# A change to a kernel

A Trainium2 kernel in raw Bass. Each change is traced through the code before it is run; then its result is given, and at the end why.

## The inputs

From the reference program:

~~~python
D_MODEL = 1024
BATCH = 1
SEQ = 256
DEPTH = 2
HEAD_DIM = 64
A_WIDTH = D_MODEL // 2
A_HEADS = A_WIDTH // HEAD_DIM
CHUNK = 128
B_WIDTH = D_MODEL // 2
CONV_WIDTH = 31
IN_WIDTH = 2 * A_WIDTH + 2 * B_WIDTH
ATTN_HEADS = D_MODEL // HEAD_DIM
DILATED_PATTERNS = ((128, 1), (512, 4), (2048, 16))
BLOCK = 128
ROPE_THETA = 10000.0
D_FF = 2816
FFN_CONV_WIDTH = 3
EPS = 1e-6
NEG = -1e30
DEPTH_2 = 1
N_BRANCH = 3
BRANCH_WIDTH = 512
SSM_HEADS = 8
SSM_HEAD_DIM = 64
SSM_INNER = 512
SSM_GROUPS = 2
SSM_STATE = 128
SSM_CONV = 4
SSD_CHUNK = 128
SSM_XBC = SSM_INNER + 2 * SSM_GROUPS * SSM_STATE
SB_HEADS = 4
SB_HEAD_DIM = 128
SB_INNER = 512
SB_BLOCK = 128
GDN_HEADS = 4
GDN_HEAD_DIM = 128
GDN_INNER = 512
GDN_CONV = 4
GDN_CHUNK = 64
MOE_GROUPS = 4
EXPERTS_PER_GROUP = 8
N_EXPERTS = 32
MOE_TOP_K = 2
EXPERT_FF = 512
MOE_BLOCK = 128
IN_SPLITS = (SSM_INNER, SSM_XBC, SSM_HEADS, 3 * SB_INNER, 3 * GDN_INNER, GDN_HEADS, GDN_HEADS, GDN_INNER, N_BRANCH * D_MODEL)
def setup_inputs(seed=0):
    out = dict(first_inputs(seed))
    for name, value in second_inputs(seed + 1).items():
        if name != "x":
            out[name + "_2"] = value
    return out
def setup_inputs(seed=0):
    import zlib
    import numpy as np
    out = dict(_drawn_inputs(seed))
    spreads = {}
    factors = {'even_b_in': 2.859,
     'even_v_ln_g': 6.631,
     'even_v_ln_b': 7.511,
     'even_b_s': 4.526,
     'even_conv_ln_g': 4.176,
     'even_conv_ln_b': 5.17,
     'odd_norm_g': 6.122,
     'ffn_norm_g': 2.906,
     'ffn_conv_b': 2.672,
     'norm_mix_2': 7.35,
     'norm_ffn_2': 6.083,
     'ssm_conv_b_2': 32.589,
     'ssm_d_2': 64.0,
     'ssm_norm_2': 29.573,
     'sb_q_norm_2': 8.0,
     'sb_k_norm_2': 8.0,
     'gdn_norm_2': 8.0,
     'b_group_2': 64.0,
     'b_router_2': 8.0}
    for name, (base, spread) in spreads.items():
        noise = np.random.default_rng([zlib.crc32(name.encode()), seed]).standard_normal(out[name].shape)
        drawn = base * np.exp(spread * noise) if base else spread * noise
        out[name] = jnp.asarray(drawn.astype(out[name].dtype))
    for name, factor in factors.items():
        out[name] = (out[name] * factor).astype(out[name].dtype)
    return out
~~~

## The kernel

This version passes the check below. Parts that the changes do not touch are left out, as marked.

~~~python
from contextlib import ExitStack
import numpy as np
import concourse.bass as bass
from concourse import mybir
F32 = mybir.dt.float32
F32R = mybir.dt.float32r
I32 = mybir.dt.int32
ALU = mybir.AluOpType
ACT = mybir.ActivationFunctionType
AX = mybir.AxisListType.X
ds = bass.ds
P = 128
T = 256
NT = T // P
D = 1024
KD = D // P
HALF = 512
KH = HALF // P
CONV = 31
FF = 2816
KF = FF // P
HEADS = 16
HD = 64
EPS = 1e-6
NEG = -1e30
RING = 4
ADA = 24
ARING = 3
E = 32
EG = 4
# ... lines 31 to 34 left out
LN_PANELS = 16
OUT0 = LN_PANELS
QKV1 = OUT0 + KD + 3 * KF
OUT1 = QKV1 + 3 * KD
BLOCK2 = OUT1 + KD + 3 * KF
PANELS = BLOCK2 + 40 + 36 + KD
def is_split(n):
    return OUT0 <= n < BLOCK2
# ... lines 43 to 50 stand in the diff
             ("ffn_cb", 2 * 44), ("final_norm", 8), ("c", 8), ("b_ada", 48), ("norm_mix", 8), ("norm_ffn", 8),
             ("ssm_cw", 32), ("ssm_cb", 8), ("ssm_norm", 4), ("ssm_d", 4), ("sb_qn", 1), ("sb_kn", 1),
             ("gdn_cw", 48), ("gdn_norm", 1)]
    at, out = 0, {}
# ... lines 55 to 58 left out
def const_arrays():
# ... lines 60 to 90 left out
    for n in range(6):
        b = 1 << n
        low = (j // (2 * b) == t // (2 * b)) & (j // b % 2 == 1) & (t // b % 2 == 0)
        if n == 0:
# ... lines 95 to 103 stand in the diff
    def __call__(self, sem, k=1):
        self.n[sem.name] = self.n.get(sem.name, 0) + k
        return self.now(sem)
    def now(self, sem):
        return self.n.get(sem.name, 0)
class Arena:
    def __init__(self, tensor, size):
        self.t, self.at, self.size = tensor, 0, size
    def take(self, n):
        self.at += n
        assert self.at <= self.size, self.at
        return self.t[:, self.at - n:self.at]
def program(nc, A, out):
    cols, ncols = col_layout()
    consts = const_arrays()
    ctx = ExitStack()
    with ctx:
        def sb(name, shape, dt=F32):
            return ctx.enter_context(nc.sbuf_tensor(name, shape, dt))
        def sem(name):
            return ctx.enter_context(nc.semaphore(name))
        x = sb("x", [P, KD, T])
        h = sb("h", [P, KD, T])
        sq = sb("sq", [P, KD, T])
        rs = sb("rs", [P, 4, T])
        cat = sb("cat", [P, KD, T])
        ring = sb("ring", [P, RING, D])
        colp = sb("colp", [P, ncols])
        nconst = sum(v.shape[1] for v in consts.values())
        cst = sb("cst", [P, nconst])
        rows = sb("rows", [P, NROWS])
# ... lines 135 to 139 left out
        K, at = {}, 0
        for name, v in consts.items():
            K[name] = cst[:, at:at + v.shape[1]]
            at += v.shape[1]
# ... lines 144 to 152 stand in the diff
            aring = sb1("aring", [P, ARING, 2 * D])
# ... lines 154 to 160 stand in the diff
            sgf = sb1("sgf", [P, 2, T])
        arena_t = sb("arena", [P, ARENA])
        lin = [ctx.enter_context(nc.psum_tensor(f"lin{b}", [P, 512], F32)) for b in range(4)]
        stat = ctx.enter_context(nc.psum_tensor("stat", [P, 4, T], F32))
        mixp = ctx.enter_context(nc.psum_tensor("mixp", [P, 4, T], F32))
        consts_loaded = sem("consts_loaded")
        extra_loaded = sem("extra_loaded")
        panel_loaded = [sem(f"panel_loaded{b}") for b in range(RING)]
        panel_done = sem("panel_done")
        w_hi_ready = sem("w_hi_ready")
        w_split = sem("w_split")
        w_split_pool = sem("w_split_pool")
        r_split = sem("r_split")
        bank_free = [sem(f"bank_free{b}") for b in range(4)]
        sq_ready = sem("sq_ready")
        sums_ready = sem("sums_ready")
        ln_done = sem("ln_done")
        rs_ready = sem("rs_ready")
        mean_ready = sem("mean_ready")
        centred = sem("centred")
        h_ready = sem("h_ready")
        dve_step = sem("dve_step")
        act_step = sem("act_step")
        tap0_done = sem("tap0_done")
# ... lines 185 to 190 stand in the diff
        mixed_ready = sem("mixed_ready")
        ya_ready = sem("ya_ready")
        yb_normed = sem("yb_normed")
        yb_ready = sem("yb_ready")
# ... lines 195 to 211 left out
        mod_read = sem("mod_read")
# ... lines 213 to 245 left out
        S2.at = mark
# ... lines 247 to 271 left out
        class Panels:
            def __init__(self, eng):
                self.eng, self.n, self.free = eng, 0, [0] * 4
            def done(self, j=0, it=None, per=RING):
                self.eng.wait_ge(panel_done, self.n + j + 1 if it is None else it * per + (self.n + j + 1))
                return (self.n + j) % RING
            def taken(self, j, it=None, per=1):
                b = (self.n + j) % RING
                v = self.free[b] + j // RING + 1
                self.eng.wait_ge(bank_free[b], v if it is None else it * per + v)
            def advance(self, k):
                for _ in range(k):
                    self.free[self.n % RING] += 1
                    self.n += 1
            def advance_down(self):
                self.n += KF
                self.free = [f + 1 for f in self.free]
            def settled(self):
# ... lines 290 to 299 stand in the diff
        v0 = a.take(KH * T).rearrange("p (k t) -> p k t", k=KH)
        sg0 = a.take(KH * T).rearrange("p (k t) -> p k t", k=KH)
        hc0 = a.take(KH * (T + PADC)).rearrange("p (k t) -> p k t", k=KH)
        cv0 = a.take(KH * T).rearrange("p (k t) -> p k t", k=KH)
        xc0 = a.take(KH * T).rearrange("p (k t) -> p k t", k=KH)
# ... lines 305 to 310 stand in the diff
        rc1 = a.take(2 * T).rearrange("p (k t) -> p k t", k=2)
        v1 = a.take(8 * T).rearrange("p (k t) -> p k t", k=8)
        vt1 = a.take(NT * D).rearrange("p (c f) -> p c f", c=NT)
        SC = 3 * P
        s1 = a.take(4 * SC).rearrange("p (b s) -> p b s", b=4)
# ... lines 316 to 321 left out
        def statbank(n):
            return stat[:, 2 * (n % 2):2 * (n % 2) + 2, :].rearrange("p a t -> p (a t)")
        def mixbank(n):
            return mixp[:, 2 * (n % 2):2 * (n % 2) + 2, :].rearrange("p a t -> p (a t)")
# ... lines 326 to 328 left out
        def _(sp):
            seen = Seen()
            n_panels = [0]
            panels_seen = Panels(sp)
            def load_panel(j=None, it=None, per=RING):
# ... lines 334 to 341 left out
                if it is None:
                    src = A["panels"][n, :, :]
                else:
                    src = A["panels"][ds(it * per + n, 1), :, :].rearrange("o p k -> p (o k)")
# ... lines 346 to 348 left out
            def load_panels(count):
                for _ in range(count):
                    load_panel()
            def load_loop(count):
                with sp.Fori(0, count // RING) as it:
                    for j in range(RING):
                        load_panel(j, it)
                n_panels[0] += count
            sp.dma_start(x[:, :, :], A["x"]).then_inc(consts_loaded, 16)
            early = 2 + P
            sp.dma_start(cst[:, 0:early], A["consts"][:, 0:early]).then_inc(consts_loaded, 16)
            sp.dma_start(colp[:, :], A["cols"]).then_inc(consts_loaded, 16)
            def load_ada(count):
                for a in range(n_ada[0], n_ada[0] + count):
                    if a >= ARING:
                        sp.wait_ge(ada_done, a - ARING + 1)
                    sp.dma_start(aring[:, a % ARING, :], A["ada"][a, :, :]).then_inc(ada_loaded[a % ARING], 16)
                n_ada[0] += count
            n_ada = [0]
            load_panels(4)
# ... lines 369 to 382 stand in the diff
                load_loop(16)
                load_panels(4)
            load_ffn()
            load_ada(3)
            load_panels(3 * KD)
            load_panels(4)
            load_ada(5)
            load_panels(KD - 4)
            load_ffn()
            load_panels(PANELS - BLOCK2)
            panels_seen.advance(LN_PANELS + KD + 2 * KF)
# ... lines 394 to 399 left out
            def load_expert(e, s, before=None):
                if before is not None:
                    sp.wait_ge(M["C"], before)
                for part, dst in ((0, e_wg), (1, e_wu)):
                    sp.dma_start(dst[:, s, :, :].rearrange("p k f -> p (k f)"),
                                 A["experts"][e, part, :, :].rearrange("e p f -> p (e f)")).then_inc(M[f"gu_loaded{s}"], 16)
                if before is not None:
                    sp.wait_ge(M["E"], before)
# ... lines 408 to 426 left out
        def _(pe):
            seen = Seen()
# ... lines 429 to 463 left out
            def linear(rhs, count, k=KD, first=False):
                for m in range(count):
                    b = split_panel() if rhs is None else panel()
                    bank(b)
                    if rhs is None:
                        split_linear(b, first and m == 0)
                    else:
                        product(b, rhs, k, first and m == 0)
                    panels.advance(1)
# ... lines 473 to 489 left out
            def sums(src, groups, k):
                pe.wait_ge(sq_ready, seen(sq_ready))
                if seen.now(ln_done):
                    pe.wait_ge(ln_done, seen.now(ln_done))
                for g in range(groups):
                    for i in range(k):
                        mm = pe.matmul(stat[:, g, :], K["ones"], src[:, g * k + i, :], start=i == 0, stop=i == k - 1,
# ... lines 497 to 511 stand in the diff
                        bank(b, it)
                        split_linear(b)
# ... lines 514 to 519 stand in the diff
                        mm = split_matmul(downbank(m // 2)[:, (m % 2) * T:(m % 2 + 1) * T], (b, slice(m * P, (m + 1) * P)),
                                          parts, first and m % 2 == 0, last)
                    mm.then_inc(panel_done, 1)
                for k in (0, 1):
                    pe.wait_ge(act_tile, base + k + 1)
                    down(split_panel(k), slice(k, k + 1), k == 0, False)
                with pe.Fori(0, 4) as it:
                    for j in range(4):
                        pe.wait_ge(act_tile, it * 4 + (base + j + 3))
                        down(split_panel(j + 2, it), ds(it * 4 + (j + 2), 1), False, False)
                for k in range(18, KF):
                    pe.wait_ge(act_tile, base + k + 1)
                    down(split_panel(k), slice(k, k + 1), False, k == KF - 1)
                panels.advance_down()
                for b in range(4):
                    stream_sum([2 * b, 2 * b + 1])
            def modulation(bank, first, count):
                for a in range(first, first + count):
                    k = a % KD
                    pe.wait_ge(ada_loaded[a % ARING], 16 * (a // ARING + 1))
                    for q in range(4):
                        mm = pe.matmul(bank[32 * q:32 * q + 32, :], c_act[:, k:k + 1].to_broadcast([P, 32]),
                                       aring[:, a % ARING, q * 512:(q + 1) * 512], start=k == 0, stop=k == KD - 1,
                                       skip_group_check=True)
                    mm.then_inc(ada_done, 1)
            def modulation_columns(bank, chunk):
                pe.wait_ge(modrow_ready, chunk + 1)
                for i in range(4):
                    mm = pe.matmul(bank[:, 4 * i:4 * i + 4], modrow[:, i * P:(i + 1) * P], K["ident"][:, 0:P:32],
                                   start=True, stop=True, skip_group_check=True)
                mm.then_inc(mod_turned, 1)
            seen(act_tile, 2)
# ... lines 552 to 574 stand in the diff
                    mm = pe.matmul(mixp[64 * (hh % 2):64 * (hh % 2) + 64, hh // 2, c * P:(c + 1) * P],
# ... lines 576 to 590 stand in the diff
                if n >= 2:
                    pe.wait_ge(qk_ready, n - 1)
                pe.matmul(stat[:, 2 * (n % 2), :], K["swap"], qs1[:, n % 2, :], start=True, stop=True)\
# ... lines 594 to 643 left out
            modulation_columns(lin[2], 2)
            pe.wait_ge(mod_read, 3)
            project(None)
# ... lines 647 to 653 stand in the diff
                        pe.wait_ge(h_ready, seen(h_ready))
                    mm = pe.matmul(mixbank(0)[:, c * 16:(c + 1) * 16], h[:, i, c * P:(c + 1) * P], wsmall[:, i, 0:16],
                                   start=i == 0, stop=i == KD - 1, skip_group_check=True)
            mm.then_inc(ev("small_ready"), 1)
            linear(h, 8)
# ... lines 659 to 957 left out
        def _(act):
            seen = Seen()
            panels = Panels(act)
            def norm(src, tiles, groups=1, width=D):
                act.activation(sq[:, 0:tiles, :], src, ACT.Square).then_inc(sq_ready, 1)
                norm_rest(groups, width)
            next_split = [OUT0]
            def split_hi(upto):
                for n in range(next_split[0], upto):
                    next_split[0] = n + 1
                    if is_split(n):
                        act.wait_ge(panel_loaded[n % RING], 16 * (n // RING + 1))
                        act.wait_ge(panel_done, n - RING + 1)
                        act.activation(w_hi[:, n % RING, :], ring[:, n % RING, :], ACT.Copy).then_inc(w_hi_ready, 1)
            def split_hi_loop(n, it):
                act.wait_ge(panel_loaded[n % RING], it * 16 + 16 * (n // RING + 1))
                act.wait_ge(panel_done, it * RING + (n - RING + 1))
                act.activation(w_hi[:, n % RING, :], ring[:, n % RING, :], ACT.Copy).then_inc(w_hi_ready, 1)
            def stream_norm(first=False, down=False):
                for m in range(0, KD, 2 if down else 1):
                    if down:
                        act.wait_ge(bank_free[m // 2], panels.free[m // 2] + 1)
# ... lines 980 to 982 left out
                    act.activation(sq[:, m:m + n, :], x[:, m:m + n, :], ACT.Square).then_inc(sq_ready, 1)
                    if not (first or down):
                        split_hi(min(panels.n + m + 5, panels.n + KD + 2))
                if down:
                    panels.advance_down()
                elif not first:
                    panels.advance(KD)
# ... lines 990 to 1001 stand in the diff
                panels.advance(1)
                if panels.n > OUT0:
# ... lines 1004 to 1010 stand in the diff
                with act.Fori(0, KF // 2) as it:
                    for j in range(4):
                        if j % 2 == 0:
                            act.wait_ge(act_tile, it * 2 + (1 + l * KF + j // 2))
                        b = panels.done(j, it)
                        tile = j // 2 + KF * (j % 2)
                        tap0(ub[:, j, :], b, colp[:, ds(it * 2 + (w2 + tile), 1)], colp[:, ds(it * 2 + (cb + tile), 1)])
                        if j % 2 == 1:
                            panels.taken(j - 1, it)
                            act.activation(sgf[:, j // 2, :], ub[:, j - 1, :], ACT.Silu).then_inc(silu_done, 1)
                        split_hi_loop(panels.n + j + RING, it)
                panels.advance(2 * KF)
                for n in range(4, 6):
                    split_hi_loop(panels.n + n, 0)
                with act.Fori(0, 4) as it:
                    for j in range(4):
                        split_hi_loop(panels.n + 6 + j, it)
                next_split[0] = panels.n + KF
                split_hi(min(panels.n + KF + 2, BLOCK2))
            act.wait_ge(consts_loaded, 48)
            stream_norm(first=True)
            act.activation(c_act[:, :], col("c", 0, KD), ACT.Silu).then_inc(silu_done, 1)
            for j in range(4):
                take(sg0[:, j, :], ACT.Sigmoid, bias=col("b_in", 12 + j))
# ... lines 1035 to 1059 stand in the diff
                    act.wait_ge(qk_ready, n - 1)
                take(qs1[:, n % 2, :])
            for n in range(8):
                take(v1[:, n, :])
            for i in range(HEADS + 2):
                if i < HEADS:
# ... lines 1066 to 1068 left out
                    for c, (a0, a1) in enumerate(((0, P), (P, 3 * P))):
                        ins = act.activation(p1[:, i % 4, a0:a1], s1[:, i % 4, a0:a1], ACT.Exp,
                                             bias=mx1[:, 2 * i + c:2 * i + c + 1], accum_out=l1[:, 2 * i + c:2 * i + c + 1])
                    ins.then_inc(exp_ready, 1)
                if i >= 2:
# ... lines 1074 to 1077 left out
                    act.activation(pt1[:, g % 4, :], statbank(g)[:, 0:SC], ACT.Copy).then_inc(pt_copied, 1)
# ... lines 1079 to 1084 left out
            def step(ins):
                ins.then_inc(act_step, 1)
                act.wait_ge(act_step, seen(act_step))
# ... lines 1088 to 1097 left out
            for m in range(KD):
                act.wait_ge(ev("x_final"), m + 1)
                act.activation(sq[:, m, :], x[:, m, :], ACT.Square).then_inc(sq_ready, 1)
            norm_rest(1, D)
            def shifted(half):
                for k in range(KD):
                    act.wait_ge(ev("h_scaled"), half * KD + k + 1)
                    act.activation(h[:, k, :], h[:, k, :], ACT.Identity, bias=mod[:, 3 * half * KD + k:3 * half * KD + k + 1])\
# ... lines 1106 to 1112 stand in the diff
            step(act.activation(spe, spe, ACT.Exp, scale=-1.0))
            act.activation(spl, spe, ACT.Ln, bias=K["one"]).then_inc(ev("small_act"), 1)
            conv_tiles(xb, 8, lambda n: col("ssm_cw", 24 + n), lambda n: col("ssm_cb", n), ev("xb_ready"))
            act.wait_ge(ev("cums_copied"), 1)
            act.activation(mdec, mdif, ACT.Exp)
            act.activation(kdec, gdif, ACT.Exp)
            act.activation(eg, cums[:, :, 8:12], ACT.Exp).then_inc(ev("decays_ready"), 1)
# ... lines 1120 to 1122 left out
            def gates(i, first, last):
                if i != BRANCHES[0] and first == 0:
                    act.wait_ge(gated, 8 * BRANCHES.index(i))
                for j in range(first, last):
                    if j % 3:
                        b = panels.done()
                        act.activation(gates8[:, 2 * (j // 3) + j % 3 - 1, :], lin[b][:, 0:T], ACT.Tanh, scale=0.5)\
                            .then_inc(bank_free[b], 1)
# ... lines 1131 to 1195 left out
            act.activation(r_e2, r_e2, ACT.Exp).then_inc(ev("top_exp"), 1)
            act.wait_ge(M["B"], 1)
            act.activation(e_hgT_flat, statbank(1), ACT.Copy).then_inc(M["hgT"], 1)
            def moe_step(it, s):
                act.wait_ge(M["C"], it * 2 + (s + 1))
                act.wait_ge(M["hid"], it * 2 + (s + 1))
                act.activation(e_sg, mixbank(0)[:, 0:T], ACT.Silu).then_inc(M["silu"], 1)
                act.wait_ge(M["B"], it * 2 + (s + 2))
                act.activation(e_hgT_flat, statbank(1), ACT.Copy).then_inc(M["hgT"], 1)
                act.wait_ge(M["E"], it * 2 + (s + 1))
                act.activation(e_yb, statbank(1), ACT.Copy).then_inc(M["yb"], 1)
# ... lines 1207 to 1211 left out
            with act.If(more == 1):
                with act.Fori(E // 2, NE // 2) as it:
                    moe_step(it, 0)
# ... lines 1215 to 1221 stand in the diff
                                   ALU.subtract).then_inc(w_split_pool, 1)
        @block.vector
        def _(dve):
            seen = Seen()
            panels = Panels(dve)
            def link(ins):
                ins.then_inc(dve_step, 1)
                dve.wait_ge(dve_step, seen(dve_step))
            next_split = [OUT0]
            def split_lo(upto):
                for n in range(next_split[0], upto):
                    next_split[0] = n + 1
# ... lines 1234 to 1240 stand in the diff
                dve.tensor_tensor(w_lo[:, n % RING, :], ring[:, n % RING, :], w_hi[:, n % RING, :].bitcast(F32), ALU.subtract)\
                    .then_inc(w_split, 1)
            def split_stream(gain):
                dve.wait_ge(rs_ready, seen(rs_ready))
                at = {}
                for k in range(KD + 2):
# ... lines 1247 to 1250 left out
                    if 1 <= k <= KD:
                        dve.wait_ge(dve_step, at["whole", k - 1])
                        dve.tensor_copy(r_hi[:, k - 1, :], h[:, k - 1, :]).then_inc(dve_step, 1)
                        at["hi", k - 1] = seen(dve_step)
                    if k >= 2:
                        dve.wait_ge(dve_step, at["hi", k - 2])
                        dve.tensor_tensor(r_lo[:, k - 2, :], h[:, k - 2, :], r_hi[:, k - 2, :].bitcast(F32), ALU.subtract)\
                            .then_inc(h_ready, 1)
            def split_rows(tiles, src):
                link(dve.tensor_copy(r_hi[:, tiles, :], src))
                return dve.tensor_tensor(r_lo[:, tiles, :], src, r_hi[:, tiles, :].bitcast(F32), ALU.subtract)
# ... lines 1262 to 1276 left out
            def ffn(l):
# ... lines 1278 to 1280 left out
                first = cols["ffn_cw"][0] + l * 3 * 2 * KF
                base = seen.now(dve_step)
                taps = l * 2 * KF
# ... lines 1284 to 1292 left out
                with dve.Fori(0, KF // 2) as it:
                    step = base
                    for j in range(4):
# ... lines 1296 to 1298 left out
                        dve.scalar_tensor_tensor(ub[:, j, 1:T], lin[b][:, 0:T - 1], colp[:, ds(it * 2 + (tile + 2 * KF), 1)],
                                                 ub[:, j, 1:T], ALU.mult, ALU.add).then_inc(dve_step, 1)
# ... lines 1301 to 1307 left out
                        dve.scalar_tensor_tensor(ub[:, j, 2:T], lin[b][:, 0:T - 2], colp[:, ds(it * 2 + tile, 1)],
                                                 ub[:, j, 2:T], ALU.mult, ALU.add).then_inc(bank_free[b], 1)
                        if j == 2:
                            hidden_lo(it, 0, step)
                        if j % 2 == 1:
                            dve.wait_ge(silu_done, it * 2 + (1 + l * KF + j // 2 + 1))
                            panels.taken(j, it)
                            dve.tensor_tensor(sgf[:, j // 2, :], sgf[:, j // 2, :], ub[:, j, :], ALU.mult).then_inc(dve_step, 1)
                            step += 1
                    split_lo_loop(panels.n + 3 + RING, it)
                    hidden_hi(it, 1, step)
# ... lines 1319 to 1324 stand in the diff
                    for j in range(4):
                        split_lo_loop(panels.n + 6 + j, it)
                next_split[0] = panels.n + KF
                split_lo(min(panels.n + KF + 2, BLOCK2))
                dve.wait_ge(panel_done, panels.n + KF)
                for b in range(4):
# ... lines 1331 to 1341 stand in the diff
                                                                            col("b_ada", 16 * chunk, 16)))
                dve.tensor_tensor(out, bank[:, 0:16].rearrange("p (i j) -> p i j", i=4), bias, ALU.add).then_inc(mod_read, 1)
            for half in range(2):
                dve.memset(hc0[:, 2 * half:2 * half + 2, 0:PADC], 0.0).then_inc(act_tile, 1)
# ... lines 1346 to 1405 stand in the diff
            split_stream(lambda k: col("odd_norm", k))
            split_lo(panels.n + 4)
            for n in range(16):
                panels.taken(0)
                panels.advance(1)
# ... lines 1411 to 1413 left out
                dve.tensor_tensor(qk1[:, n, :], rc1[:, 0, :], rc1[:, 1, :], ALU.add).then_inc(qk_ready, 1)
# ... lines 1415 to 1423 left out
            bias = cst[:, bias_at:bias_at + SC]
# ... lines 1425 to 1718 left out
            groups, experts = r_lg[:, :, 0:EG], r_lg[:, :, EG:EG + E]
            first_max(r_goh, groups, r_best, EG)
            dve.tensor_tensor(r_ge, groups, wide(r_best, EG), ALU.subtract).then_inc(ev("route_in"), 1)
            for c in range(NT):
                v = experts[:, c, :].rearrange("p (g e) -> p g e", g=EG)
                dst = r_ml[:, c, :].rearrange("p (g e) -> p g e", g=EG)
# ... lines 1725 to 1727 left out
            for c in range(NT):
                dst = r_ml[:, c, :].rearrange("p (g e) -> p g e", g=EG)
# ... lines 1730 to 1800 left out
def kernel(**inputs):
# ... lines 1802 to 1805 left out
    def tiles(v):
# ... lines 1807 to 1820 left out
    def ffn(l):
        up = columns(g["ffn_w_up"][l]).reshape(2, KF, P, D).transpose(1, 0, 2, 3).reshape(2 * KF, P, D)
        return [up, g["ffn_w_down"][l].reshape(KF, P, D)]
    even, w_in = columns(g["even_w_in"][0]), g["w_in_2"][0]
    ada = _np.ascontiguousarray(g["w_ada_2"][0].reshape(KD, P, 3, 2 * D).transpose(2, 0, 1, 3).reshape(ADA, P, 2 * D))
# ... lines 1826 to 1829 left out
    for first, end in ((XBC0, DT0), (Z0, XBC0), (GQ0, GAB0), (SB0, GQ0), (GG0, BR0)):
# ... lines 1831 to 1834 left out
        stream.append(_np.concatenate([branch, pairs], axis=1).reshape(12, P, D))
    stream.append(columns(g["w_out_2"][0]))
    panels = _np.ascontiguousarray(_np.concatenate(stream, axis=0))
    experts = _np.ascontiguousarray(_np.stack([
        g["w_gate_2"][0].reshape(E, KD, P, HALF).transpose(0, 2, 1, 3).reshape(E, P, KD * HALF),
        g["w_up_2"][0].reshape(E, KD, P, HALF).transpose(0, 2, 1, 3).reshape(E, P, KD * HALF),
        g["w_down_2"][0].reshape(E, KH, P, D).transpose(0, 2, 1, 3).reshape(E, P, KH * D)], axis=1))
    layout, _ = col_layout()
    arrays = {
        "cols": _np.ascontiguousarray(_np.concatenate([tiles(source[k]) for k in layout], axis=1)),
# ... lines 1845 to 1856 stand in the diff
    aps = {k: nc.dram_tensor(f"in_{k}", v.shape, _mybir.dt.float32, kind="ExternalInput").ap() for k, v in arrays.items()}
    out = nc.dram_tensor("out_x", (P, KD, T), _mybir.dt.float32, kind="ExternalOutput").ap()
# ... lines 1859 to 1862 left out
~~~

## The check

Each version is built for the chip and then run in the instruction-level simulator with its race detector on. The run must end, and the outputs must be finite and agree with the reference within bounds. A version can fail by a data race, a semaphore race, a deadlock, NaN or inf, wrong values, a read of memory that it has not written, or a refusal by the build. The simulator fills memory that was never written with NaN and refuses most reads of bytes that still belong to an earlier tile. The race detector takes semaphore waits and drains, with what follows from them, as order. Queue order serves between TensorE's matmuls and transposes, except in the row-tile case below; on another engine it does not order a compute instruction's write after an earlier compute instruction's read, whatever the distance. It also counts as data races, when nothing orders them, two engines on one PSUM bank and 32-partition quadrant, reads included; two matmuls from different row tiles of one tiling mode into one bank and quadrant; and two Pool instructions in which different Q7 cores both read or both write the same 16 partitions, the cores being counted from each operand's start partition. A wait on an engine's compute instruction covers its earlier compute instructions. Most reads of SBUF or PSUM bytes last written under another tensor's name are refused, padding included.

## Change 1, to the kernel above

~~~diff
--- before.py
+++ after.py
@@ -43,8 +43,10 @@
 def splits_before(n):
     return sum(is_split(m) for m in range(n))
 POOL_SLOT = 3
-def lower_parts(n, slots):
-    return sum(is_split(m) and m % RING in slots for m in range(n))
+def on_pool(n):
+    return n % RING == POOL_SLOT or OUT0 <= n < OUT0 + RING
+def lower_parts(n, pool):
+    return sum(is_split(m) and on_pool(m) == pool for m in range(n))
 def col_layout():
     sizes = [("even_norm", 8), ("b_in", 16), ("vln_g", 4), ("vln_b", 4), ("conv_w", CONV * 4), ("conv_b", 4),
              ("cln_g", 4), ("cln_b", 4), ("odd_norm", 8), ("ffn_norm", 16), ("ffn_cw", 2 * 3 * 44),
@@ -95,9 +97,8 @@
             out["low0"] = low
         out[f"lowT{n}"] = low.T
     return {k: np.ascontiguousarray(v, dtype=np.float32) for k, v in out.items()}
-ROWS = {"b_s": (0, 1024), "b_route": (1024, 36), "dt_bias": (1060, 8), "gdn_dt_bias": (1068, 4),
-        "a_log": (1072, 8), "gdn_a_log": (1080, 4)}
-NROWS = 1084
+ROWS = {"b_route": (0, 36), "dt_bias": (36, 8), "gdn_dt_bias": (44, 4), "a_log": (48, 8), "gdn_a_log": (56, 4)}
+NROWS = 60
 class Seen:
     def __init__(self):
         self.n = {}
@@ -144,9 +145,6 @@
         def col(name, i=0, n=1):
             a = cols[name][0] + i
             return colp[:, a:a + n]
-        def row(name):
-            a, m = ROWS[name]
-            return rows[:, a:a + m]
         with ExitStack() as first_block:
             def sb1(name, shape, dt=F32, stack=first_block):
                 return stack.enter_context(nc.sbuf_tensor(name, shape, dt))
@@ -154,7 +152,7 @@
             w_hi, w_lo = sb1("w_hi", [P, RING, D], F32R), sb1("w_lo", [P, RING, D], F32R)
             r_hi, r_lo = sb1("r_hi", [P, KD, T], F32R), sb1("r_lo", [P, KD, T], F32R)
             with ExitStack() as mixers:
-                MIXERS = 14016
+                MIXERS = 14528
                 mixers_t = sb1("mixers", [P, MIXERS], stack=mixers)
             hid_hi, hid_lo = sb1("hid_hi", [P, KF, T], F32R), sb1("hid_lo", [P, KF, T], F32R)
             ub = sb1("ub", [P, 4, T])
@@ -185,6 +183,7 @@
         silu_done = sem("silu_done")
         act_tile = sem("act_tile")
         conv_step = sem("conv_step")
+        v_scaled = sem("v_scaled")
         v_normed = sem("v_normed")
         vt_ready = sem("vt_ready")
         vt_copied = sem("vt_copied")
@@ -290,10 +289,9 @@
                 for b in range(4):
                     self.eng.wait_ge(bank_free[b], self.free[b])
         def wait_split(eng, n, it=None):
-            slots = (POOL_SLOT,) if n % RING == POOL_SLOT else [s for s in range(RING) if s != POOL_SLOT]
-            event = w_split_pool if n % RING == POOL_SLOT else w_split
-            v = lower_parts(n, slots) + 1
-            eng.wait_ge(event, v if it is None else it * len(slots) + v)
+            event = w_split_pool if on_pool(n) else w_split
+            v = lower_parts(n, on_pool(n)) + 1
+            eng.wait_ge(event, v if it is None else it * (1 if on_pool(n) else RING - 1) + v)
         a = Arena(mixers_t, MIXERS)
         PADC = CONV - 1
         u0 = a.take(KH * T).rearrange("p (k t) -> p k t", k=KH)
@@ -305,6 +303,7 @@
         vt0 = a.take(NT * HALF).rearrange("p (c f) -> p c f", c=NT)
         ws0 = a.take(8 * P).rearrange("p (h t) -> p h t", h=8)
         wsm0 = a.take(8 * P).rearrange("p (h t) -> p h t", h=8)
+        bs0 = a.take(4 * P).rearrange("p (j t) -> p j t", j=4)
         a = Arena(mixers_t, MIXERS)
         qk1 = a.take(16 * T).rearrange("p (k t) -> p k t", k=16)
         qs1 = a.take(2 * T).rearrange("p (k t) -> p k t", k=2)
@@ -369,14 +368,17 @@
             sp.dma_start(cst[:, early:], A["consts"][:, early:]).then_inc(extra_loaded, 16)
             sp.dma_start(rows[:, :], A["rows"].partition_broadcast(P)).then_inc(extra_loaded, 16)
             sp.dma_start(ws0[:, :, :], A["even_w_s"]).then_inc(extra_loaded, 16)
+            sp.dma_start(bs0[:, :, :], A["b_s"]).then_inc(extra_loaded, 16)
             sp.dma_start(wsmall[:, :, :], A["w_small"]).then_inc(extra_loaded, 16)
-            for _ in range(LN_PANELS // 2 - 2):
+            for _ in range(4):
                 load_ada(1)
                 load_panels(2)
+            load_panels(4)
+            load_ada(5)
+            load_panels(4)
             load_ada(2)
-            load_panels(4)
-            load_ada(8)
             load_panels(KD - 4)
+            load_ada(5)
             def load_ffn():
                 load_loop(2 * KF)
                 load_panels(2)
@@ -497,15 +499,17 @@
                                        skip_group_check=True)
                 mm.then_inc(sums_ready, 1)
                 seen(ln_done)
-            def mean(src, n):
+            def mean(src, dst):
                 for i in range(KH):
-                    mm = pe.matmul(mixp[:, 2 * n, :], K["mean512"], src[:, i, :], start=i == 0, stop=i == KH - 1)
+                    mm = pe.matmul(dst, K["mean512"], src[:, i, :], start=i == 0, stop=i == KH - 1)
                 mm.then_inc(mean_ready, 1)
-            def ffn():
+            def ffn(chunk=None):
                 for j in range(4):
                     b = split_panel(j)
                     bank(b)
                     split_linear(b, first=j == 0)
+                if chunk is not None:
+                    modulation_columns(mixbank(1), chunk)
                 with pe.Fori(1, KF // 2) as it:
                     for j in range(4):
                         b = split_panel(j, it)
@@ -514,6 +518,8 @@
                 panels.advance(2 * KF)
                 base = seen.now(act_tile)
                 seen(act_tile, KF)
+                if chunk is not None:
+                    pe.wait_ge(mod_read, chunk + 1)
                 def down(b, k, first, last):
                     parts = [t[:, k, :].rearrange("p k t -> p (k t)") for t in (hid_hi, hid_lo)]
                     for m in range(KD):
@@ -552,23 +558,33 @@
             pe.wait_ge(consts_loaded, 48)
             for m in range(KD):
                 stream_sum([m])
-            for pair in range(8):
+            for pair in range(4):
                 linear(h, 2, first=pair == 0)
                 if pair == 0:
                     pe.wait_ge(silu_done, seen(silu_done))
                 modulation(statbank(1), pair, 1)
+            linear(h, 4)
+            v_taken = list(panels.free)
+            linear(h, 1)
+            for b in range(4):
+                pe.wait_ge(bank_free[b], v_taken[b])
+            pe.wait_ge(extra_loaded, 80)
+            mean(v0, mixp[:, 0, :])
+            linear(h, 1)
+            sums(sq, 1, KH)
+            linear(h, 2)
+            modulation(statbank(1), 4, 1)
             panels.settled()
-            pe.wait_ge(extra_loaded, 64)
-            mean(v0, 0)
-            modulation_columns(statbank(1), 0)
-            modulation(lin[1], 8, 4)
-            sums(sq, 1, KH)
-            pe.wait_ge(v_normed, 1)
-            for c in range(NT):
-                for j in range(KH):
+            pe.wait_ge(conv_step, CONV * KH)
+            mean(cv0, lin[3][:, 0:T])
+            for j in range(KH):
+                pe.wait_ge(v_normed, j + 1)
+                for c in range(NT):
                     mm = pe.transpose(mixbank(c)[:, j * P:(j + 1) * P], v0[:, j, c * P:(c + 1) * P], K["ident"])
-                mm.then_inc(vt_ready, 1)
-            modulation(lin[1], 12, 4)
+                    if j == KH - 1:
+                        mm.then_inc(vt_ready, 1)
+            modulation(statbank(1), 5, 1)
+            sums(sq[:, KH:2 * KH, :], 1, KH)
             pe.wait_ge(vt_copied, 2)
             for hh in range(8):
                 for c in range(NT):
@@ -576,15 +592,14 @@
                                    vt0[:, c, hh * HD:(hh + 1) * HD], wsm0[:, hh, :], start=True, stop=True,
                                    skip_group_check=True)
             mm.then_inc(mixed_ready, 1)
-            modulation_columns(lin[1], 1)
-            pe.wait_ge(conv_step, CONV * KH)
+            modulation(statbank(1), 6, 2)
             pe.wait_ge(ya_ready, 1)
-            mean(cv0, 1)
-            sums(sq, 1, KH)
+            modulation(mixbank(1), 8, 3)
             pe.wait_ge(r_split, 1 + KH)
-            pe.wait_ge(mod_read, 2)
             project(None)
-            ffn()
+            modulation(mixbank(1), 11, 5)
+            modulation_columns(statbank(1), 0)
+            ffn(1)
             def swap_halves(n):
                 b = (qk_first + n) % 4
                 pe.wait_ge(bank_free[b], panels.free[b])
@@ -647,7 +662,7 @@
             ffn()
             for m in range(KD):
                 stream_sum([m])
-            pe.wait_ge(extra_loaded, 64)
+            pe.wait_ge(extra_loaded, 80)
             for c in range(NT):
                 for i in range(KD):
                     if c == 0:
@@ -990,12 +1005,12 @@
                 norm_rest(1, D)
                 if not first:
                     split_hi(panels.n + 4)
-            def norm_rest(groups, width):
+            def norm_rest(groups, width, at=0):
                 act.wait_ge(sums_ready, seen(sums_ready))
-                act.activation(rs[:, 0:groups, :], stat[:, 0:groups, :], ACT.Ln, bias=K["eps"], scale=1.0 / width)\
+                act.activation(rs[:, at:at + groups, :], stat[:, 0:groups, :], ACT.Ln, bias=K["eps"], scale=1.0 / width)\
                     .then_inc(ln_done, 1)
                 act.wait_ge(ln_done, seen(ln_done))
-                act.activation(rs[:, 0:groups, :], rs[:, 0:groups, :], ACT.Exp, scale=-0.5).then_inc(rs_ready, 1)
+                act.activation(rs[:, at:at + groups, :], rs[:, at:at + groups, :], ACT.Exp, scale=-0.5).then_inc(rs_ready, 1)
             def take(dst, func=ACT.Copy, **kw):
                 b = panels.done()
                 act.activation(dst, lin[b][:, 0:T], func, **kw).then_inc(bank_free[b], 1)
@@ -1004,7 +1019,9 @@
                     split_hi(panels.n + RING)
             def tap0(dst, b, w, bias):
                 act.activation(dst, lin[b][:, 0:T], ACT.Identity, bias=bias, scale=w).then_inc(tap0_done, 1)
-            def ffn(l):
+            def ffn(l, first=None):
+                if first is not None:
+                    first()
                 w2 = cols["ffn_cw"][0] + (l * 3 + 2) * 2 * KF
                 cb = cols["ffn_cb"][0] + l * 2 * KF
                 act.activation(sgf[:, 0, 0:1], K["one"], ACT.Silu)
@@ -1035,25 +1052,39 @@
                 panels.advance(1)
             for j in range(4):
                 take(v0[:, j, :], ACT.Gelu_apprx_tanh, bias=col("b_in", 4 + j))
-            for j in range(4):
+            def gelu_u(j):
                 take(u0[:, j, :], ACT.Gelu_apprx_tanh, bias=col("b_in", j))
             def modulation_row(bank, chunk):
                 act.wait_ge(ada_done, 8 * (chunk + 1))
                 if chunk:
                     act.wait_ge(mod_turned, chunk)
                 act.activation(modrow[:, :], bank, ACT.Copy).then_inc(modrow_ready, 1)
-            modulation_row(statbank(1), 0)
-            act.wait_ge(centred, 1)
-            norm(xc0, KH, width=HALF)
+            def squares(k, n):
+                act.wait_ge(centred, n)
+                act.activation(sq[:, k:k + KH, :], (xc0, sg0)[n - 1], ACT.Square).then_inc(sq_ready, 1)
+            gelu_u(0)
+            squares(0, 1)
+            gelu_u(1)
+            norm_rest(1, HALF)
+            gelu_u(2)
+            split_hi(OUT0 + 2)
+            gelu_u(3)
+            for j in range(KH):
+                act.wait_ge(v_scaled, j + 1)
+                act.activation(v0[:, j, :], v0[:, j, :], ACT.Identity, bias=col("vln_b", j)).then_inc(v_normed, 1)
+            squares(KH, 2)
+            norm_rest(1, HALF, 1)
             split_hi(OUT0 + 4)
-            modulation_row(lin[1][:, :], 1)
-            act.wait_ge(centred, 2)
-            norm(xc0, KH, width=HALF)
+            act.wait_ge(ya_ready, 1)
+            act.activation(r_hi[:, 0:KH, :], cat[:, 0:KH, :], ACT.Copy).then_inc(yb_ready, 1)
             act.wait_ge(yb_normed, 1)
             for j in range(KH):
-                act.activation(cat[:, KH + j, :], cv0[:, j, :], ACT.Silu, bias=col("cln_b", j)).then_inc(yb_ready, 1)
+                act.activation(cat[:, KH + j, :], cv0[:, j, :], ACT.Silu, bias=col("cln_b", j)).then_inc(act_step, 1)
+                act.wait_ge(act_step, seen(act_step))
+                act.activation(r_hi[:, KH + j, :], cat[:, KH + j, :], ACT.Copy).then_inc(yb_ready, 1)
+            modulation_row(statbank(1), 0)
             stream_norm()
-            ffn(0)
+            ffn(0, lambda: modulation_row(mixbank(1), 1))
             stream_norm(down=True)
             for n in range(16):
                 if n >= 2:
@@ -1106,7 +1137,7 @@
                         .then_inc(h_ready, 1)
             shifted(0)
             act.wait_ge(ev("small_in"), 1)
-            act.wait_ge(extra_loaded, 64)
+            act.wait_ge(extra_loaded, 80)
             act.activation(ea, rows[:, ROWS["a_log"][0]:ROWS["a_log"][0] + 12], ACT.Exp)
             act.activation(beta_in, beta_in, ACT.Exp, scale=-1.0)
             step(act.activation(spe, spin, ACT.Abs))
@@ -1215,7 +1246,11 @@
                     moe_step(it, 1)
         @block.gpsimd
         def _(pool):
-            first = OUT0 + (POOL_SLOT - OUT0) % RING
+            for n in range(OUT0, OUT0 + RING):
+                pool.wait_ge(w_hi_ready, splits_before(n) + 1)
+                pool.tensor_tensor(w_lo[:, n % RING, :], ring[:, n % RING, :], w_hi[:, n % RING, :].bitcast(F32),
+                                   ALU.subtract).then_inc(w_split_pool, 1)
+            first = OUT0 + RING + (POOL_SLOT - OUT0) % RING
             with pool.Fori(0, (BLOCK2 - first + RING - 1) // RING) as it:
                 pool.wait_ge(w_hi_ready, it * RING + (splits_before(first) + 1))
                 pool.tensor_tensor(w_lo[:, POOL_SLOT, :], ring[:, POOL_SLOT, :], w_hi[:, POOL_SLOT, :].bitcast(F32),
@@ -1234,7 +1269,7 @@
                     if is_split(n):
                         split_lo_loop(n)
             def split_lo_loop(n, it=None):
-                if n % RING == POOL_SLOT:
+                if on_pool(n):
                     return
                 v = splits_before(n) + 1
                 dve.wait_ge(w_hi_ready, v if it is None else it * RING + v)
@@ -1319,6 +1354,9 @@
                     hidden_lo(it, 1, step + 1)
                 seen(dve_step, 4 * KF)
                 panels.advance(2 * KF)
+                if l == 0:
+                    modulations(statbank(1), 0)
+                    modulations(mixbank(1), 1)
                 for n in range(4, 6):
                     split_lo_loop(panels.n + n)
                 with dve.Fori(0, 4) as it:
@@ -1331,11 +1369,6 @@
                     dve.tensor_tensor(x[:, 2 * b:2 * b + 2, :], x[:, 2 * b:2 * b + 2, :],
                                       downbank(b).rearrange("p (m t) -> p m t", m=2), ALU.add).then_inc(bank_free[b], 1)
                 panels.advance_down()
-            def centre(src, n):
-                dve.wait_ge(mean_ready, n + 1)
-                dve.tensor_tensor(xc0, src, mixp[:, 2 * n:2 * n + 1, :].broadcast_to([P, KH, T]), ALU.subtract)\
-                    .then_inc(centred, 1)
-                dve.wait_ge(centred, n + 1)
             def modulations(bank, chunk):
                 dve.wait_ge(mod_turned, chunk + 1)
                 out, bias = (ap.rearrange("p (j i) -> p i j", j=4) for ap in (mod[:, 16 * chunk:16 * chunk + 16],
@@ -1346,60 +1379,70 @@
             dve.wait_ge(act_tile, 2)
             dve.wait_ge(consts_loaded, 48)
             scale_stream(lambda k: col("even_norm", k), h_ready)
-            for j in range(KH):
+            taps, last = [0] * KH, [0] * KH
+            def gate_tile(j):
                 panels.taken(0)
                 b = panels.done(1)
                 dve.scalar_tensor_tensor(hc0[:, j, PADC:], lin[b][:, 0:T], col("b_in", 8 + j), sg0[:, j, :], ALU.add, ALU.mult)\
                     .then_inc(bank_free[b], 1)
                 panels.advance(2)
-            panels.advance(8)
-            for b in (1, 3):
-                dve.wait_ge(bank_free[b], 2)
-            for j in range(KH):
-                dve.tensor_scalar(cv0[:, j, :], hc0[:, j, 0:T], col("conv_w", j), col("conv_b", j), ALU.mult, ALU.add)\
-                    .then_inc(conv_step, 1)
-            with dve.Fori(1, CONV) as tap:
-                for j in range(KH):
-                    dve.wait_ge(conv_step, tap * KH + (j - 3))
-                    dve.scalar_tensor_tensor(cv0[:, j, :], hc0[:, j, ds(tap, T)], colp[:, ds(tap * KH + (cols["conv_w"][0] + j), 1)],
-                                             cv0[:, j, :], ALU.mult, ALU.add).then_inc(conv_step, 1)
-            dve.wait_ge(extra_loaded, 64)
+                dve.wait_ge(bank_free[b], panels.free[b])
+            def convolve(tiles, rounds):
+                for _ in range(rounds):
+                    for j in tiles:
+                        tap, w = taps[j], col("conv_w", taps[j] * KH + j)
+                        if tap == 0:
+                            ins = dve.tensor_scalar(cv0[:, j, :], hc0[:, j, 0:T], w, col("conv_b", j), ALU.mult, ALU.add)
+                        else:
+                            dve.wait_ge(conv_step, last[j])
+                            ins = dve.scalar_tensor_tensor(cv0[:, j, :], hc0[:, j, tap:tap + T], w, cv0[:, j, :], ALU.mult, ALU.add)
+                        ins.then_inc(conv_step, 1)
+                        taps[j], last[j] = tap + 1, seen(conv_step)
+            def centre(dst, src, mean, n):
+                dve.wait_ge(mean_ready, n)
+                dve.tensor_tensor(dst, src, mean.unsqueeze(1).broadcast_to([P, KH, T]), ALU.subtract).then_inc(centred, 1)
+                dve.wait_ge(centred, n)
+            gate_tile(0)
+            convolve((0,), 16)
+            dve.wait_ge(extra_loaded, 80)
             link(dve.tensor_tensor(wsm0, ws0, K["upto"].unsqueeze(1).broadcast_to([P, 8, P]), ALU.mult))
+            gate_tile(1)
+            convolve((0, 1), 9)
+            gate_tile(2)
+            convolve((0, 1, 2), 6)
+            gate_tile(3)
+            convolve((1, 2, 3), 16)
+            panels.advance(4)
             panels.settled()
-            centre(v0, 0)
+            centre(xc0, v0, mixp[:, 0, :], 1)
+            convolve((2, 3), 9)
+            convolve((3,), 6)
+            panels.advance(4)
             dve.wait_ge(rs_ready, seen(rs_ready))
             for j in range(KH):
-                ins = dve.scalar_tensor_tensor(v0[:, j, :], xc0[:, j, :], col("vln_g", j), rs[:, 0, :], ALU.mult, ALU.mult)
-            link(ins)
-            for j in range(KH):
-                ins = dve.tensor_scalar(v0[:, j, :], v0[:, j, :], col("vln_b", j), None, ALU.add)
-            ins.then_inc(v_normed, 1)
+                dve.scalar_tensor_tensor(v0[:, j, :], xc0[:, j, :], col("vln_g", j), rs[:, 0, :], ALU.mult, ALU.mult)\
+                    .then_inc(v_scaled, 1)
+            dve.wait_ge(conv_step, CONV * KH)
+            centre(sg0, cv0, lin[3][:, 0:T], 2)
             for c in range(NT):
                 dve.wait_ge(vt_ready, c + 1)
                 dve.tensor_copy(vt0[:, c, :], mixbank(c)).then_inc(vt_copied, 1)
-            split_lo(OUT0 + 4)
             dve.wait_ge(mixed_ready, 1)
-            bs = row("b_s").rearrange("p (j two t) -> p j two t", two=2, t=P)
-            for half in range(2):
-                for c in range(NT):
-                    o = 64 * half
-                    ins = dve.tensor_tensor(xc0[o:o + 64, :, c * P:(c + 1) * P], mixp[o:o + 64, :, c * P:(c + 1) * P],
-                                            bs[o:o + 64, :, half, :], ALU.add)
+            panels.settled()
+            for c in range(NT):
+                s = slice(c * P, (c + 1) * P)
+                ins = dve.tensor_tensor(xc0[:, :, s], mixp[:, :, s], bs0, ALU.add)
             link(ins)
             dve.tensor_tensor(cat[:, 0:KH, :], xc0, u0, ALU.mult).then_inc(ya_ready, 1)
-            dve.wait_ge(ya_ready, 1)
-            split_rows(slice(0, KH), cat[:, 0:KH, :]).then_inc(r_split, 1)
-            modulations(statbank(1), 0)
-            modulations(lin[1], 1)
-            dve.wait_ge(conv_step, CONV * KH)
-            centre(cv0, 1)
             dve.wait_ge(rs_ready, seen(rs_ready))
             for j in range(KH):
-                ins = dve.scalar_tensor_tensor(cv0[:, j, :], xc0[:, j, :], col("cln_g", j), rs[:, 0, :], ALU.mult, ALU.mult)
+                ins = dve.scalar_tensor_tensor(cv0[:, j, :], sg0[:, j, :], col("cln_g", j), rs[:, 1, :], ALU.mult, ALU.mult)
             ins.then_inc(yb_normed, 1)
-            for j in range(KH):
+            for j in range(1 + KH):
+                tiles = slice(0, KH) if j == 0 else slice(KH + j - 1, KH + j)
                 dve.wait_ge(yb_ready, j + 1)
-                split_rows(slice(KH + j, KH + j + 1), cat[:, KH + j:KH + j + 1, :]).then_inc(r_split, 1)
+                dve.tensor_tensor(r_lo[:, tiles, :], cat[:, tiles, :], r_hi[:, tiles, :].bitcast(F32), ALU.subtract)\
+                    .then_inc(r_split, 1)
             residual(8)
             ffn(0)
             panels.settled()
@@ -1845,12 +1888,13 @@
         "x": _np.ascontiguousarray(g["x"][0].T.reshape(KD, P, T).transpose(1, 0, 2)),
         "consts": _np.concatenate(list(const_arrays().values()), axis=1),
         "rows": _np.concatenate([v.reshape(-1) for v in (
-            g["even_b_s"], g["b_group_2"], g["b_router_2"], g["ssm_dt_bias_2"], g["gdn_dt_bias_2"], g["ssm_a_log_2"],
+            g["b_group_2"], g["b_router_2"], g["ssm_dt_bias_2"], g["gdn_dt_bias_2"], g["ssm_a_log_2"],
             g["gdn_a_log_2"])]),
         "even_w_s": _np.ascontiguousarray(g["even_w_s"][0].transpose(2, 0, 1)),
         "w_small": _np.ascontiguousarray(_np.concatenate(
             [g["w_in_2"][0][:, DT0:DT0 + 8], g["w_in_2"][0][:, GAB0:GAB0 + 8], g["w_group_2"][0], g["w_router_2"][0]],
             axis=1).reshape(KD, P, 52).transpose(1, 0, 2)),
+        "b_s": _np.ascontiguousarray(_np.repeat(g["even_b_s"][0].reshape(4, 2, 1, P), HD, axis=2).reshape(4, P, P).transpose(1, 0, 2)),
         "panels": panels, "ada": ada, "experts": experts,
     }
     nc = _bacc.Bacc("TRN2", target_bir_lowering=False, num_devices=1)
~~~

### Trace

1. The diff, in order.
   - `on_pool` and `lower_parts(n, pool)` move the `w_lo` splits of panels 16..18 to Pool, where panel 19's already was. `wait_split`, `split_lo_loop` and the Pool block follow.
   - `ROWS` loses `b_s`. A new `bs0` (512 columns) goes into the mixer arena, and `MIXERS` goes from 14016 to 14528. `extra_loaded` targets go from 64 to 80.
   - New semaphore `v_scaled`.
   - SP: a new order of `load_ada` and `load_panels`.
   - PE: `mean(src, dst)`, `ffn(chunk)`, and modulation, mean, sums and transposes interleaved anew over `mixp`, `stat` and `lin[3]`.
   - ACT: `norm_rest(..., at)`, `squares`, `gelu_u`, an early `split_hi(OUT0 + 2)`, the v bias, and `r_hi` copies.
   - DVE: the convolution unrolled between gate tiles, `centre(dst, ...)`, and `r_lo` only.
   - Host: array `b_s`.

2. Split counts. OUT0 = 16, QKV1 = 16+8+66 = 90, OUT1 = 114, BLOCK2 = 188.
   - Panels 16, 17, 18, 19 wait for `w_split_pool` at 1, 2, 3, 4. Panels 20, 21, 22 wait for `w_split` at 1, 2, 3. Panel 23 waits for `w_split_pool` at 5.
   - Pool's loop starts at 16+4+3 = 23 and makes (188-23+3)//4 = 42 trips, the last for panel 187. Its first wait is `w_hi_ready` at 7+1 = 8, which is panel 23's.
   - Loop strides are 1 for Pool and 3 for DVE, as `wait_split` has them. The counts agree.

3. Constants and space. `extra_loaded` receives five DMAs: consts tail, rows, ws0, bs0, wsmall. That is 80, and every printed wait says 80. `bs0` takes 4*128 = 512 columns, exactly the growth of `MIXERS`. `rows` shrinks by 1024 columns, so total SBUF falls by 4 KiB a partition. `bs0` is written by its DMA before DVE's wait at 80.
   - The layout also holds. `b_s` on partition p, tile j is head 2j + p//64, matching `mixp[64 * (hh % 2)..., hh // 2]`.

4. SP totals.
   - Panels: `load_panels(4)`, four rounds of 2, then 4, 4 and `KD - 4` = 4, giving 24 = LN_PANELS + KD.
   - Ada tiles: 4 + 5 + 2 + 5 = 16, and 8 more come later, making ADA = 24.
   - Both totals are right, so only the order is left to examine.

5. SP order with its waits.
   - First `load_panels(4)` takes panels 0..3. The four rounds take ada 0..3 and panels 4..11. The next `load_panels(4)` takes panels 12..15.
   - `load_ada(5)` then covers a = 4..8. The line is `sp.wait_ge(ada_done, a - ARING + 1)` with ARING = 3. So a=4 waits for 2, a=5 for 3, a=6 for 4, a=7 for 5 and a=8 for 6.
   - Only after that does `load_panels(4)` issue panels 16..19. SP is one instruction stream, so panel 16 is not issued until `ada_done` is 6.

6. When does `ada_done` reach 6? `modulation` increments it once for each a.
   - The loop `for pair in range(4)` gives a = 0..3, so 4.
   - `modulation(statbank(1), 4, 1)`, after all sixteen linears, gives 5.
   - The sixth is `modulation(statbank(1), 5, 1)`. Before it stand `panels.settled()`, `pe.wait_ge(conv_step, CONV * KH)`, `mean(cv0, ...)` and the transpose loop with `pe.wait_ge(v_normed, j + 1)` for j = 0..3.

7. What do `settled` and `v_normed` need? `settled` waits for every bank to be freed, including the bank of panel 15, which ACT frees in `gelu_u(3)`. `v_normed` is incremented by ACT after `gelu_u(3)`.
   - ACT's order is `gelu_u(0)`, `squares(0, 1)`, `gelu_u(1)`, `norm_rest(1, HALF)`, `gelu_u(2)`, `split_hi(OUT0 + 2)`, `gelu_u(3)`, then the v bias loop.

8. Question: can `split_hi(OUT0 + 2)` pass before `ada_done` is 6?
   - It takes n = 16 and 17, both true under `is_split`, with `next_split` still at 16. An earlier call would move it, but `stream_norm(first=True)` skips `split_hi`, and `take` calls it only when `panels.n > OUT0`.
   - For n = 16 it runs `act.wait_ge(panel_loaded[0], 16 * (16 // 4 + 1))`, which is 80. Slot 0's loads are panels 0, 4, 8, 12, totalling 64. Panel 16 brings the fifth 16. So ACT waits for exactly the load of step 5.
   - The other wait, `panel_done` at 13, is met by then.

9. The chain closed: ACT at `split_hi` waits for panel 16. SP, at a = 8, waits for `ada_done` 6 with 5 reached. PE, in `settled()`, waits for the free of panel 15's bank, which ACT gives only after `split_hi`. All three hold.
   - Can another party break it? `ada_done` is raised only in `modulation`, on PE. The lines left out in `load_panel` follow SP's wait at a = 8 and cannot issue the DMA ahead of it. DVE's first `panels.settled()` covers panels 0..11, and its conv needs no panel 16, so neither helps.
   - In the old order SP loaded a = 6, 7 before panel 16, needing only 4 and 5, and the first eight modulations ran in the pair loop without such waits. The cycle is new.

10. Earlier points reached before the stall.
   - `mean(v0, mixp[:, 0, :])` comes after the bank frees of panels 8..11, so ACT's v writes are complete.
   - `squares(0, 1)` waits for `centred` 1. DVE reaches `centre` after `panels.settled()`, which the v takes satisfy.
   - `sums(sq, 1, KH)` writes `stat[:, 0, :]` in bank 0 of `stat`, while modulation uses `statbank(1)`, another bank.
   - `norm_rest` gets its `sums_ready`. `v_scaled` increments on DVE follow `rs_ready`. A collision there is not seen.
   - The unrolled convolution waits on `last[j]` for each tile. Per-tile totals: tile 0 has 16+9+6 = 31, tile 1 has 9+6+16 = 31, tile 2 has 6+16+9 = 31, tile 3 has 16+9+6 = 31. PE's `CONV * KH` = 124 is reachable.

11. Weighing. The split counts, space, loads and conv totals hold. The three-engine wait of step 9 depends on no timing: every schedule arrives with `ada_done` at 5. The forecast is that the run stops with ACT, SP and PE waiting on one another, before block one's output projection starts.

Verdict before the run: it deadlocks (chance of passing: 3 in 100).

### Result

The version deadlocked.

~~~text
DeadlockException: Deadlock detected!
simulate(): machine quiescent with 10 timeline(s) still parked — deadlock:
  Core 0: ACT waits for SP, SP waits for PE, PE waits for ACT.
  The program has branches, so an instruction said to be still to come may never run.
  Core 0: ACT is stuck at I-5527 (EventSemaphore, just before kernel.py:986): panel_loaded0 (Sem102) is 64 and must be >= 80. SP I-104 (DMACopy, kernel.py:345) would add 16, but comes 1 instruction after I-102, where SP is stuck; 37 more instructions would add to it.
  Core 0: SP is stuck at I-102 (DMACopy, kernel.py:364): ada_done (Sem152) is 5 and must be >= 6. PE I-1081 (Matmult, kernel.py:547) would add 1, but comes 16 instructions after I-1060, where PE is stuck; 18 more instructions would add to it.
  Core 0: PE is stuck at I-1060 (EventSemaphore, just before kernel.py:504): bank_free3 (Sem114) is 3 and must be >= 4. ACT I-5533 (Activation, kernel.py:1016) would add 1, but comes 4 instructions after I-5527, where ACT is stuck; 35 more instructions would add to it.
  Core 0: PL is stuck at I-6647 (TensorTensor, kernel.py:1251): w_hi_ready (Sem107) is 0 and must be >= 1. ACT I-5528 (Activation, kernel.py:986) would add
~~~

## Trying a fix

Step 9 holds: `panel_loaded0` 64 of 80 parks ACT, `ada_done` 5 of 6 parks SP, `bank_free3` 3 of 4 parks PE. Tile 8 must follow panel 16. Likewise tile 14 needs `ada_done` 12 before panel 24, while PE likely sits in `project(None)` with 11.

~~~diff
--- before.py
+++ after.py
@@ -375,9 +375,9 @@
                 load_panels(2)
             load_panels(4)
+            load_ada(4)
+            load_panels(4)
             load_ada(5)
-            load_panels(4)
-            load_ada(2)
             load_panels(KD - 4)
-            load_ada(5)
+            load_ada(3)
             def load_ffn():
                 load_loop(2 * KF)
@@ -595,8 +595,8 @@
             modulation(statbank(1), 6, 2)
             pe.wait_ge(ya_ready, 1)
-            modulation(mixbank(1), 8, 3)
+            modulation(mixbank(1), 8, 5)
             pe.wait_ge(r_split, 1 + KH)
             project(None)
-            modulation(mixbank(1), 11, 5)
+            modulation(mixbank(1), 13, 3)
             modulation_columns(statbank(1), 0)
             ffn(1)
~~~

Tile 7 needs only `ada_done` 5, so panels 16..19 load and ACT frees bank 3. Tiles 8..12 precede panel 20, and PE consumes them before `project(None)`. `ada_done` is then 13, enough for tile 15 and so panel 24, which ACT's `stream_norm` needs before its sixth square. Ada totals stay 16. Main risk: a race or wrong value that the deadlock hid in the rearranged mixer, or a left-out wait. Chance of passing: 77 in 100.

The patched version passed the check.

The pass confirms that the three-way wait is gone and shows no race or wrong value behind it; the patched version was not run on a chip. It cures the fault, but runs modulation tiles 11 and 12 before `project(None)` instead of after it. That half rests on a guess at the left-out `project`, and no run tested either half alone. No other printed place needs mending.

## Why change 1 failed

SP issues in order, so a panel queued behind a reuse wait inherits it: `ada_done` at `a - ARING + 1` must be within what PE reaches without that panel. Before the change, panels 16 to 19 followed a = 7, whose wait of 5 fell inside the eight modulations of the pair loop, ahead of `panels.settled()`.

A chip would hang too: the waits are the program's own, and the Trainium skill's page on debugging hangs lists unsatisfiable semaphore waits as a cause.

The trace in hindsight. The forecast was right, and steps 5 to 9 decided it. Step 9's remark on the left-out lines of `load_panel` is confirmed: the message puts the DMA that would add 16 after the instruction where SP is stuck. The run stopped before the split waits of step 2 and before `bs0` of step 3 is read, so the patched version's pass supports those, not this result. The points of step 10 lie before the stall. The trace did not follow the later `load_ada(5)` against ACT's splits of panels 24 and 25; the patch changes that place too, but no run shows whether it would have stalled.

To carry over. When loads of two streams are reordered on one issuing engine, take each reuse wait's value and ask whether the consumer can reach it without any load queued behind that wait, including loads another engine prefetches or splits early.
